# A change to a kernel

A Trainium2 kernel in raw Bass. Each change is traced through the code before it is run; then its result is given, and at the end why.

## The inputs

From the reference program:

~~~python
D_MODEL = 1024
BATCH = 1
SEQ = 256
DEPTH = 2
GRID_W = 64
CTX_LEN = 256
N_MIXERS = 4
EPS = 1e-6
ROPE_THETA = 10000.0
Q_BLOCK = 128
FNET_GROUPS = 8
FNET_GROUP_DIM = D_MODEL // FNET_GROUPS
DIFF_HEAD_DIM = 64
DIFF_HEADS = D_MODEL // (2 * DIFF_HEAD_DIM)
HGRN_EXPAND = 128
HGRN_HEADS = D_MODEL // HGRN_EXPAND
HGRN_HEAD_V = D_MODEL // HGRN_HEADS
HGRN_FORGET_DIM = HGRN_HEADS * HGRN_EXPAND
HGRN_CHUNK = 64
GQA_HEAD_DIM = 128
GQA_Q_HEADS = D_MODEL // GQA_HEAD_DIM
GQA_KV_HEADS = 2
GQA_GROUP = GQA_Q_HEADS // GQA_KV_HEADS
D_FF = -(-8 * D_MODEL // (3 * 256)) * 256
N_FNET_LAYERS = len(range(0, DEPTH, N_MIXERS))
N_DIFF_LAYERS = len(range(1, DEPTH, N_MIXERS))
N_HGRN_LAYERS = len(range(2, DEPTH, N_MIXERS))
N_GQA_LAYERS = len(range(3, DEPTH, N_MIXERS))
DEPTH_2 = 1
D_MIX = D_MODEL
D_LRU = D_MIX // 2
LRU_HEADS = 8
LRU_HEAD_DIM = D_LRU // LRU_HEADS
CONV_WIDTH = 4
LRU_C = 8.0
D_GLA = D_MIX - D_LRU
GLA_HEADS = 4
GLA_DV = D_GLA // GLA_HEADS
TOP_K = 2
def setup_inputs(seed=0):
    out = dict(first_inputs(seed))
    for name, value in second_inputs(seed + 1).items():
        if name != "x":
            out[name + "_2"] = value
    return out
def setup_inputs(seed=0):
    import zlib
    import numpy as np
    out = dict(_drawn_inputs(seed))
    spreads = {}
    factors = {'diff_q_gain': 3.458,
     'diff_k_gain': 4.78,
     'lru_br_2': 18.485,
     'lru_bi_2': 3.961,
     'gla_ba_2': 8.0,
     'b_coarse_2': 8.0,
     'b_fine_2': 8.0,
     'diff_subln_gain': 2.671}
    for name, (base, spread) in spreads.items():
        noise = np.random.default_rng([zlib.crc32(name.encode()), seed]).standard_normal(out[name].shape)
        drawn = base * np.exp(spread * noise) if base else spread * noise
        out[name] = __import__('jax').numpy.asarray(drawn.astype(out[name].dtype))
    for name, factor in factors.items():
        out[name] = (out[name] * factor).astype(out[name].dtype)
    return out
~~~

## The kernel

This version passes the check below. Parts that the changes do not touch are left out, as marked.

~~~python
import math
from contextlib import ExitStack
import numpy as np
import concourse.bass as bass
from concourse import mybir
F32 = mybir.dt.float32
F32R = mybir.dt.float32r
I32 = mybir.dt.int32
U32 = mybir.dt.uint32
ALU = mybir.AluOpType
ACT = mybir.ActivationFunctionType
AX = mybir.AxisListType.X
P = 128
D = 1024
KC = 8
L = 256
# ... lines 17 to 20 left out
NP = NE // 2
# ... lines 22 to 26 left out
SLOTS = 64
# ... lines 28 to 37 left out
NCON = 0
# ... lines 39 to 100 left out
UNITS = [x for b in range(4) for x in (("q", b, 0), ("k", b, 0), ("k", b, 1))]
TURNED = [u for u, x in enumerate(UNITS) if x[2] == 0]
def unit_block(u):
    what, b, _ = UNITS[u]
# ... lines 105 to 111 left out
    def at(self, *name):
        return self.sem, self.value[name]
    def up(self, *name):
        self.count += 1
        assert self.value[name] == self.count, name
        return self.sem, 1
    def end(self):
        return self.sem, self.total
# ... lines 120 to 122 left out
    def up(self):
        self.count += 1
        return self.sem, 1
    def now(self):
        return self.sem, self.count
def program(nc, wblk, cols_d, cons_d, small_d, wa2_d, xin_d, xnat_d, dft_d, rope_d, out_d):
    ctx = ExitStack()
    with ctx:
# ... lines 131 to 134 left out
        def signal(name, events):
            return Signal(sem(name), events)
        ring = sb("ring", [P, RING, BW])
        cols = sb("cols", [P, NCOL])
        cons = sb("cons", [P, NCON])
        small = sb("small", [P, NSM + 1024])
        wa2 = sb("wa2", [16, 256])
        xT = sb("xT", [P, KC, L2])
        rst = sb("rst", [P, 2, L2])
        tmp = sb("tmp", [P, 4, L2])
        mod = sb("mod", [P, 3, 96])
        amod = sb("amod", [P, 80])
        pick = sb("pick", [P, 2, 32])
        tiny = sb("tiny", [P, 256])
        lcol = sb("lcol", [P, 64])
        flag = sb("flag", [P, 1], I32)
        stage = []
        def own(name, shape, dt=F32):
            g = nc.sbuf_tensor(name, shape, dt)
            stage.append(g)
            return g.__enter__()
# ... lines 156 to 186 left out
        att = own("att", [P, 15872])
        give_back(2)
        ffn_memory(1)
        XH = (own("Hh2", [P, KC, L], F32R), own("Hl2", [P, KC, L], F32R))
        XM = (own("Mh", [P, KC, L], F32R), own("Ml", [P, KC, L], F32R))
        wls = own("wls", [P, 2, KC * 16], F32R)
# ... lines 193 to 198 stand in the diff
        hM = sb("hTm", [P, KC, L])
        Sw = sb("Sw", [P, 2, L], F32R)
        xg = sb("xg", [P, 2, KC, 256])
        hide_mem = own("hide", [P, 4096])
        give_back()
        h2 = [sb("h2hi", [P, 2, D], F32R), sb("h2lo", [P, 2, D], F32R)]
        Gs = sb("Gs", [P, 2, 2, 256], F32R)
# ... lines 206 to 208 left out
        bank = [twin[i // 2][:, (i % 2) * 512:(i % 2 + 1) * 512] for i in range(8)]
# ... lines 210 to 226 left out
        def col(name, i=0, n=1):
            a = CAT[name][0] + i
            return cols[:, a:a + n]
        def con(name):
            return cons[:, KAT[name][0]:KAT[name][1]]
        def sml(name):
            return small[:, SAT[name][0]:SAT[name][1]]
        def rop(name):
            return rope[:, RAT[name][0]:RAT[name][1]]
        def modcol(layer, s, chunk6, c):
            o = s * 48 + chunk6 * 8 + c
            return mod[:, layer, o:o + 1]
        eps = lcol[:, 60:61]
        ident, ones = con("ident"), con("ones")
        LAT, CX = (0, L), (L, L2)
        NORM_N = (L2, L2, L2, L, L, L, L)
        NORM_SQ = (None, chunks(FHID[0]), part(att, 0, KC, L2), part(att, 2048, KC, L), narrow(FHID[1]), sq5, xg[:, 0, :, :])
        NORM_STREAMS = ((LAT, CX), (LAT, CX), (LAT, CX), (LAT,), (LAT,), (LAT,), (LAT,))
        NORM_MOD = ((0, 0), (0, 3), (1, 0), (1, 3), (2, 0), (2, 3), None)
        NORM_GAIN = (("ng", 0), ("ng", 8), ("ng", 16), ("ng", 24), ("gmix", 0), ("gffn", 0), ("gfin", 0))
        NORM_A = {}
# ... lines 248 to 251 left out
        NORM_A[6, 0] = col("gfin", 0, 8)
        NORM_DST = (None, FH[0], AH, FH[1], XH, hM, hM)
# ... lines 254 to 302 left out
        for n, (layer, s) in enumerate(SETS):
            mine = [[("sum", n)]] if layer == 1 else [[(n, k)] for k in range(8)]
            mine[-1].append(("rows", n))
# ... lines 306 to 309 left out
        s_adat = signal("ada_columns", [(n,) for n in range(9)])
# ... lines 311 to 321 stand in the diff
        s_xsum = signal("token_squares", [(t,) for t in range(4)])
# ... lines 323 to 374 left out
        s_xa = signal("mixer_act", [("wlh",), ("lam",), ("in", 0), ("ge",), ("in", 1), ("e3",), ("e1",), ("e2",), ("e4",),
                                    ("wr", 0), ("wr", 1), ("wi", 0), ("wi", 1), ("ket",), ("th",), ("a2",), ("a",), ("in", 2), ("root",),
                                    ("in", 3), ("in", 8), ("oh", 0), ("oh", 1), ("oh", 2), ("oh", 3), ("lh", 0), ("lh", 1), ("lh", 2), ("lh", 3),
                                    ("groot",), ("in", 9), ("mh", 0), ("mh", 1)])
        s_xv = signal("mixer_dve", [("wll",), ("lam",), ("glr",), ("rate",), ("z",), ("gs",), ("cv", 0), ("cv", 1), ("gq",), ("gk",), ("gb",), ("cv", 2), ("cv", 3),
                                    ("gv", 0), ("qd",), ("kd",), ("gv", 1), ("la",), ("st", 0), ("st", 1), ("st", 2), ("u0",), ("u",)]
                      + [("sc", t2, h) for t2 in range(2) for h in range(4)] + [("scan", c) for c in range(4)] + [("ll", c) for c in range(4)]
# ... lines 382 to 394 stand in the diff
        s_fin = signal("final_added", [(c,) for c in range(KC)])
        r_gxp = signal("r_gathered", [(q, j) for q in range(8) for j in (1, 0, 3, 2)])
# ... lines 397 to 399 left out
        r_sel = signal("r_selected", [(q,) for q in range(8)])
        r_gxv = signal("r_gathered_dve", [(q, j) for q in range(8) for j in (0, 2)])
        r_gxa = signal("r_gathered_act", [(q, j) for q in range(8) for j in (1, 3)])
        r_sil = signal("r_gates", [(p,) for p in range(NP)])
        r_hid = signal("r_hidden", [(p,) for p in range(NP)])
        r_hidT = signal("r_hidden_turned", [(p,) for p in range(NP)])
        r_gw = signal("r_weights", [(p,) for p in range(NP)])
        r_sw = signal("r_weights_turned", [(p,) for p in range(NP)])
# ... lines 408 to 413 stand in the diff
# ... lines 414 to 490 left out
        wrt = sml("wrt").rearrange("p (k c) -> p k c", k=KC)
        iota, slot_row, tri = con("iota"), con("slot"), con("tri")
        comb = ms[:, 0:64].rearrange("p (t e) -> p t e", t=2)
        rk = ms[:, 64:128].rearrange("p (t e) -> p t e", t=2)
        rkm = ms[:, 128:192].rearrange("p (t e) -> p t e", t=2)
        asg = ms[:, 192:256].rearrange("p (t e) -> p t e", t=2)
        Gw = xT[:, 2:4, L:L2].rearrange("p j (t n) -> p j t n", t=2)
# ... lines 498 to 503 stand in the diff
        sg = flat_x[:, 640:2688].rearrange("p (j k n) -> p j k n", j=2, k=4)
# ... lines 505 to 512 stand in the diff
# ... lines 513 to 517 left out
        def sync(e):
# ... lines 519 to 524 left out
            def room(i):
# ... lines 526 to 530 left out
                elif i == 1:
                    e.wait_ge(*s_xp.end())
                    e.wait_ge(*s_xa.end())
                    e.wait_ge(*s_xv.end())
# ... lines 535 to 540 stand in the diff
# ... lines 541 to 543 left out
                elif i >= 0:
# ... lines 545 to 549 left out
                if n == 17:
                    e.dma_start(xT[:, :, :], xin_d).then_inc(s_x, 16)
# ... lines 552 to 554 left out
            for c in (0, 4):
# ... lines 556 to 565 stand in the diff
# ... lines 566 to 590 left out
            def sums(r, cs=range(KC)):
                n = NORM_N[r]
                out = bank[SUM_BANK[r]][:, 0:n]
                for c in cs:
                    if c % 2 and r < 6:
                        e.wait_ge(*s_sqv.at(r, c))
                    else:
                        e.wait_ge(*s_sqa.at(r, c))
# ... lines 599 to 604 stand in the diff
# ... lines 605 to 1060 left out
                mixer_out(b, range(4))
# ... lines 1062 to 1084 stand in the diff
            e.matmul(b[:, 0:NE], tri, asg[:, 0, :], start=True, stop=True)
            e.matmul(b[:, 32:64], ones, asg[:, 0, :], start=True, stop=False)
# ... lines 1087 to 1093 stand in the diff
                pe_routed(e)
# ... lines 1095 to 1122 stand in the diff
                e.wait_ge(*landed(tags[0]))
# ... lines 1124 to 1129 left out
            def gate_up(p):
                q, o = p // 2, 128 * (p % 2)
                lhs = lambda k, i: xg[:, q % 2, k, o + 64 * i:o + 64 * i + 64]
# ... lines 1133 to 1144 stand in the diff
                elif p:
                    e.wait_ge(*r_sw.at(14))
# ... lines 1147 to 1165 left out
            def scatter(p, half):
                e.wait_ge(*r_sw.at(p))
                for part_ in range(2):
                    e.wait_ge(*(r_ol if part_ else r_oh).at(p, half))
                    for c in range(4 * half, 4 * half + 4):
                        t = e.matmul(acc(c), osp[:, part_, c * P:(c + 1) * P], Sw[:, p % 2, :], start=p == 0 and part_ == 0 and c % 2 == 0,
                                     stop=p == NP - 1 and part_ == 1, skip_group_check=True)
# ... lines 1173 to 1180 stand in the diff
                    gate_up(p)
# ... lines 1182 to 1186 left out
                    spread(p)
# ... lines 1188 to 1197 stand in the diff
                for kh in range(2):
                    for i in range(2):
# ... lines 1200 to 1202 left out
                        for kk in range(4):
                            for f in range(4):
# ... lines 1205 to 1212 left out
                                t = e.matmul(bank[4 + 2 * i + f // 2][:, (f % 2) * L:(f % 2 + 1) * L], w[:, kk, f * P:(f + 1) * P],
                                             hM[:, 4 * kh + kk, 0:L], start=kh == 0 and kk == 0 and f % 2 == 0, stop=kh == 1 and kk == 3,
                                             skip_group_check=True)
                        t.then_inc(*s_rel.up(*tag))
            def up(p):
                for i in range(2):
                    x = 2 * p + i
                    e.wait_ge(*d_selv.at(x))
                    e.wait_ge(*d_cta.at("comb"))
                    if p:
                        e.wait_ge(*d_hid.at(2 * p - 2, 3))
                    e.matmul(bank[4 + i][:, 0:L], selb[0:NE, :], combT[0:NE, :], start=True, stop=True).then_inc(*d_selp.up(x))
                all_tokens(p, "eg")
                all_tokens(p, "eu")
# ... lines 1227 to 1247 left out
        def act(e):
# ... lines 1249 to 1264 left out
            def square(r, c, ready):
                n = NORM_N[r]
                ready(c)
                e.activation(NORM_SQ[r][:, c, 0:n], xT[:, c, 0:n], ACT.Square).then_inc(*s_sqa.up(r, c))
# ... lines 1269 to 1271 left out
            def root(r):
                n = NORM_N[r]
                e.wait_ge(*s_sum.at(r))
                e.activation(rst[:, 0, 0:n], bank[SUM_BANK[r]][:, 0:n], ACT.Sqrt, bias=eps, scale=1.0 / D).then_inc(*s_root.up(r))
            def high(r):
                layer, chunk6 = NORM_MOD[r]
                dst = NORM_DST[r] if r == 5 else NORM_DST[r][0]
                for c in range(KC):
                    for s, (a, b) in enumerate(NORM_STREAMS[r]):
                        if c == 0:
                            e.wait_ge(*modulated(layer, s, chunk6))
                        e.wait_ge(*s_ny.at(r, c, s))
                        e.activation(dst[:, c, a:b], NORM_SQ[r][:, c, a:b], ACT.Identity, bias=modcol(layer, s, chunk6, c)).then_inc(*s_nh.up(r, c, s))
# ... lines 1285 to 1538 left out
            for c in range(4):
                e.wait_ge(*s_xg.at("y", c))
                e.activation(XM[0][:, c, :], mix[:, c, :], ACT.Copy).then_inc(*s_xa.up("lh", c))
            split(4 * (BLK["wout", 0] + 1))
            e.wait_ge(*s_xp.at("gsum"))
            e.activation(groot, bank[6][:, 0:64].rearrange("p (j x) -> p x j", x=8)[:, 0, :], ACT.Sqrt, bias=eps, scale=1.0 / P).then_inc(*s_xa.up("groot"))
            split(4 * (BLK["wout", 1] + 1))
            project(9)
# ... lines 1547 to 1563 stand in the diff
                e.activation(tiny[:, o + 48:o + 52], tiny[:, o:o + 4], ACT.Exp, bias=tiny[:, o + 38:o + 39],
                             accum_out=tiny[:, o + 52:o + 53]).then_inc(*s_gexp.up(t2))
            for t2 in range(2):
# ... lines 1567 to 1572 stand in the diff
                act_routed(e)
            with e.Else():
# ... lines 1575 to 1586 stand in the diff
# ... lines 1587 to 1591 left out
# ... lines 1592 to 1599 stand in the diff
# ... lines 1600 to 1602 left out
# ... lines 1603 to 1610 stand in the diff
                for i in range(2):
# ... lines 1612 to 1615 left out
                    e.activation(wbc[:, i, :], bank[4 + i][:, 0:L], ACT.Copy).then_inc(*d_wbc.up(x))
# ... lines 1617 to 1623 left out
        def pool(e):
# ... lines 1625 to 1659 left out
            for u in range(12):
# ... lines 1661 to 1676 left out
                else:
                    gain = rop("kgain")[:, 0:128].rearrange("p (o n) -> p o n", o=1).to_broadcast([P, 4, 128])
# ... lines 1679 to 1701 left out
            for m in range(2):
                v2 = mix[:, 4 + 2 * m:6 + 2 * m, :]
                e.wait_ge(*s_xa.at("oh", 2 * m + 1))
# ... lines 1705 to 1710 stand in the diff
            e.wait_ge(*own_v.now())
            e.reciprocal(s, s).then_inc(*own_v.up())
            e.wait_ge(*own_v.now())
            e.tensor_tensor(s, s, x, ALU.mult).then_inc(*own_v.up())
            e.wait_ge(*own_v.now())
# ... lines 1716 to 1725 left out
        def dve(e):
# ... lines 1727 to 1759 left out
            def square(r, c, ready):
                n = NORM_N[r]
                ready(c)
                e.tensor_tensor(NORM_SQ[r][:, c, 0:n], xT[:, c, 0:n], xT[:, c, 0:n], ALU.mult).then_inc(*s_sqv.up(r, c))
# ... lines 1764 to 1766 left out
            def gains(r):
                layer, chunk6 = NORM_MOD[r]
                name, o = NORM_GAIN[r]
                for s in range(len(NORM_STREAMS[r])):
                    e.wait_ge(*modulated(layer, s, chunk6 + 1))
                    m = mod[:, layer, s * 48 + chunk6 * 8 + 8:s * 48 + chunk6 * 8 + 16]
                    t = e.scalar_tensor_tensor(NORM_A[r, s], m, 1.0, col(name, o, 8), ALU.add, ALU.mult)
                    if r:
                        t.then_inc(*own_v.up())
                if r == 0:
                    t.then_inc(*s_a0.up(0))
            def normed(r):
                n = NORM_N[r]
                e.wait_ge(*s_root.at(r))
                e.reciprocal(rst[:, 0, 0:n], rst[:, 0, 0:n]).then_inc(*own_v.up())
                e.wait_ge(*own_v.now())
                pair = 1 <= r < 5
                def low(c):
                    layer, chunk6 = NORM_MOD[r]
                    hi, lo = NORM_DST[r]
                    for s, (a, b) in enumerate(NORM_STREAMS[r]):
                        e.wait_ge(*s_nh.at(r, c, s))
                        e.scalar_tensor_tensor(lo[:, c, a:b], NORM_SQ[r][:, c, a:b], modcol(layer, s, chunk6, c), hi[:, c, a:b].bitcast(F32),
                                               ALU.add, ALU.subtract).then_inc(*s_nl.up(r, c, s))
                for c in range(KC):
                    for s, (a, b) in enumerate(NORM_STREAMS[r]):
                        y = (hM if r == 6 else NORM_SQ[r])[:, c, a:b]
                        e.scalar_tensor_tensor(y, xT[:, c, a:b], NORM_A[r, s][:, c:c + 1], rst[:, 0, a:b], ALU.mult, ALU.mult).then_inc(*s_ny.up(r, c, s))
                    if pair and c:
                        low(c - 1)
                if pair:
                    low(KC - 1)
# ... lines 1799 to 2169 left out
            def low_heads(pr):
                o2 = slice(4 + 2 * pr, 6 + 2 * pr)
                e.wait_ge(*s_xa.at("mh", pr))
                e.tensor_tensor(XM[1][:, o2, :], mix[:, o2, :], XM[0][:, o2, :].bitcast(F32), ALU.subtract).then_inc(*s_xv.up("ml", pr))
            factor(0)
            gated(0)
            factor(1)
# ... lines 2177 to 2195 stand in the diff
            def first_max(vals, n, m, eq, ix, oh):
                for t in both:
                    e.tensor_reduce(col_of(t, m), col_of(t, vals, n), AX, ALU.max).then_inc(*own_v.up())
# ... lines 2199 to 2201 left out
                for t in both:
                    e.wait_ge(own_v.sem, own_v.count - 1)
                    e.tensor_tensor(col_of(t, eq, n), col_of(t, eq, n), iota[:, 0:n], ALU.mult).then_inc(*own_v.up())
                for t in both:
                    e.wait_ge(own_v.sem, own_v.count - 1)
                    e.tensor_reduce(col_of(t, ix), col_of(t, eq, n), AX, ALU.min).then_inc(*own_v.up())
                for t in both:
# ... lines 2209 to 2216 stand in the diff
            for t in both:
                e.tensor_scalar(col_of(t, 38), col_of(t, 36), -1.0, None, ALU.mult).then_inc(*s_rv.up("m1", t))
            for t in both:
                e.tensor_scalar(col_of(t, 56, 8), col_of(t, 4, 8), col_of(t, 44), None, ALU.mult).then_inc(*own_v.up())
# ... lines 2221 to 2226 left out
            for t in both:
                e.wait_ge(own_v.sem, own_v.count - 1)
                e.scalar_tensor_tensor(col_of(t, 56, 8), col_of(t, 74, 8), -3.0e38, col_of(t, 56, 8), ALU.mult, ALU.add).then_inc(*own_v.up())
            e.wait_ge(*own_v.now())
            first_max(56, 8, 82, 66, 65, 84)
# ... lines 2232 to 2237 stand in the diff
                    r = e.tensor_scalar(asg[:, t, 8 * g:8 * g + 8], col_of(t, 108, 8), col_of(t, 44 + g), None, ALU.mult)
# ... lines 2239 to 2244 stand in the diff
            for t in both:
                e.wait_ge(*s_gexp.at(t))
                e.reciprocal(col_of(t, 53), col_of(t, 52)).then_inc(*own_v.up())
# ... lines 2248 to 2258 left out
            for t in both:
                e.wait_ge(own_v.sem, own_v.count - 1)
                e.scalar_tensor_tensor(col_of(t, 100, 8), col_of(t, 84, 8), col_of(t, 96), col_of(t, 100, 8), ALU.mult, ALU.add).then_inc(*own_v.up())
            for t in both:
                e.wait_ge(*own_v.now())
# ... lines 2264 to 2279 stand in the diff
            with e.Else():
                dve_dense(e)
            for c in range(KC):
                if c % 4 == 0:
# ... lines 2284 to 2300 stand in the diff
                for t2 in range(2):
                    for i in range(2):
                        x = 2 * p + i
# ... lines 2304 to 2318 stand in the diff
                        e.wait_ge(*r_trp.at(p - 1))
# ... lines 2320 to 2326 left out
                if p >= 1:
                    e.wait_ge(*r_gs.at(p - 1))
                    for half in range(2):
                        r = slice(half * 512, (half + 1) * 512)
                        e.wait_ge(*r_oh.at(p - 1, half))
                        if p >= 2:
                            e.wait_ge(*r_sc.at(p - 2, half))
# ... lines 2334 to 2343 stand in the diff
                for i in range(2):
# ... lines 2345 to 2347 left out
                    select(x)
                for i in range(2):
# ... lines 2350 to 2353 left out
                    for f in range(4):
                        dst = hide[:, p % 2, i, f, :]
# ... lines 2356 to 2361 left out
        def _(e):
            sync(e)
        @block.scalar
        def _(e):
            act(e)
        @block.vector
        def _(e):
            dve(e)
        @block.gpsimd
        def _(e):
            pool(e)
        @block.tensor
        def _(e):
# ... lines 2375 to 2464 left out
    for name, src in (("qgain", "diff_q_gain"), ("kgain", "diff_k_gain")):
# ... lines 2466 to 2473 left out
    puts("rbias", np.tile(np.concatenate([w["b_coarse_2"][0], w["b_fine_2"][0]])[None], (P, 1)))
# ... lines 2475 to 2477 left out
    for name, src in (("wr", "lru_wr_2"), ("wi", "lru_wi_2")):
# ... lines 2479 to 2483 left out
    cons, dft = constants()
# ... lines 2485 to 2492 left out
~~~

## The check

Each version is built for the chip and then run in the instruction-level simulator with its race detector on. The run must end, and the outputs must be finite and agree with the reference within bounds. A version can fail by a data race, a semaphore race, a deadlock, NaN or inf, wrong values, a read of memory that it has not written, or a refusal by the build. The simulator fills memory that was never written with NaN and refuses most reads of bytes that still belong to an earlier tile.

## Change 1, to the kernel above

~~~diff
--- before.py
+++ after.py
@@ -193,6 +193,7 @@
         mx = own("mx", [P, 14608])
         give_back(2)
         sq5 = own("squares5", [P, KC, L])
+        zM = own("scaled5", [P, KC, L])
         give_back()
         osp = own("outs", [P, 2, D], F32R)
         give_back()
@@ -311,11 +312,11 @@
         s_mod = signal("modulation", [(n, s) for n in range(9) for s in range(1 if n >= 6 else 2)])
         def modulated(layer, s, chunk6):
             return s_mod.at(3 * layer + chunk6 // 2, s)
-        s_sqa = signal("squares_act", [(r, c) for r in range(1, 6) for c in range(0, KC, 2)] + [(6, c) for c in range(KC)])
-        s_sqv = signal("squares_dve", [(r, c) for r in range(1, 6) for c in range(1, KC, 2)])
+        s_sqa = signal("squares_act", [(r, c) for r in range(1, 5) for c in range(0, KC, 2)] + [(6, c) for c in range(KC)])
+        s_sqv = signal("squares_dve", [(r, c) for r in range(1, 5) for c in range(1, KC, 2)] + [(5, c) for c in range(KC)])
         s_sum = signal("sums", [(r,) for r in range(1, 7)])
         s_root = signal("roots", [(r,) for r in range(1, 7)])
-        triples = [(r, c, s) for r in range(1, 7) for c in range(KC) for s in range(len(NORM_STREAMS[r]))]
+        triples = [(r, c, s) for r in (1, 2, 3, 4, 6) for c in range(KC) for s in range(len(NORM_STREAMS[r]))]
         s_ny = signal("normed", triples)
         s_nh = signal("normed_high", [t for t in triples if t[0] < 6])
         s_nl = signal("normed_low", [t for t in triples if 1 <= t[0] < 5])
@@ -382,13 +383,17 @@
                       + [("gdiag",), ("gm", 0), ("ml", 0), ("gm", 1), ("ml", 1)])
         s_xg = signal("mixer_pool", [("ke",), ("gx",)] + [("y", c) for c in range(4)] + [("osq", 0), ("osq", 1)])
         s_mxx = signal("mixer_added", [(c,) for c in range(KC)])
+        TURN = ((0, 0), (1, 0), (0, 1), (1, 1))
+        s_a5 = signal("router_gains", [("gain",), ("rows",), ("const",), ("rstd",)])
+        s_cr = signal("router_constant", [("cr",)])
+        s_z = signal("tokens_scaled", [(c,) for c in range(KC)])
         s_lg = signal("router_logits", [("lg",)])
-        s_htr = signal("tokens_turned", [(t2, q) for t2 in range(2) for q in range(2)])
-        s_hth = signal("tokens_high", [(t2, q) for t2 in range(2) for q in range(2)])
-        s_htl = signal("tokens_low", [(t2, q) for t2 in range(2) for q in range(2)])
+        s_htr = signal("tokens_turned", TURN)
+        s_hth = signal("tokens_high", TURN)
+        s_htl = signal("tokens_low", TURN)
         s_gexp = signal("group_exp", [(t2,) for t2 in range(2)])
         s_texp = signal("top_exp", [(t2,) for t2 in range(2)])
-        s_rv = signal("routing_dve", [("m1", 0), ("m1", 1), ("asg", 0), ("asg", 1), ("d", 0), ("d", 1), ("comb", 0), ("comb", 1), ("flag",), ("rkm",)])
+        s_rv = signal("routing_dve", [("m1", 0), ("m1", 1), ("asg", 0), ("asg", 1), ("d", 0), ("d", 1), ("rkm",), ("flag",), ("comb", 0), ("comb", 1)])
         s_rank = signal("ranks", [("rank",)])
         s_rel = signal("experts_used", MOE)
         s_done = signal("experts_done", [(0,), (1,)])
@@ -408,6 +413,10 @@
         r_gs = signal("r_slot_weights", [(p,) for p in range(NP)])
         r_oh = signal("r_out_high", [(p, half) for p in range(NP) for half in range(2)])
         r_ol = signal("r_out_low", [(p, half) for p in range(NP) for half in range(2)])
+        d_dg = signal("d_diagonals", [("dg",)])
+        d_bc = signal("d_factors", [("bc",)])
+        d_hy = signal("d_normed", [(c,) for c in range(KC)])
+        d_hm = signal("d_shifted", [(c,) for c in range(KC)])
         d_ct = signal("d_weights_pe", [(0,), (1,)])
         d_cta = signal("d_weights_act", [("comb",)])
         d_selv = signal("d_select", [(x,) for x in range(NE)])
@@ -498,6 +507,10 @@
         sgb, hrow = rst[:, 0, :], rst[:, 1, :]
         hidT = xT[:, 4:8, L:L2].rearrange("p k (j n) -> p j k n", j=2)
         gslot = tiny[:, 200:202]
+        A5 = NORM_A[5, 0]
+        wsum, crow, rstd = rst[:, 1, 0:36], rst[:, 1, 64:100], rst[:, 1, 128:130]
+        nrow = xg.rearrange("p a b c -> p (a b c)")[:, 0:2 * D].rearrange("p (t f) -> p t f", t=2)
+        TURN_BANK = {(0, 0): 6, (0, 1): 7, (1, 0): 3, (1, 1): 2}
         flat_x = xg.rearrange("p a b c -> p (a b c)")
         selb = flat_x[:, 0:P]
         wbc = flat_x[:, 128:640].rearrange("p (j n) -> p j n", j=2)
@@ -505,8 +518,11 @@
         hide = hide_mem.rearrange("p (a j k n) -> p a j k n", a=2, j=2, k=4)
         combT = flat_x[:, 2688:2944]
         def gathered_chunks(q, j):
-            c = 4 * (j // 2) + j % 2
-            return xg[:, q % 2, c:c + 3:2, :]
+            for i in range(2):
+                c = 4 * (j // 2) + 2 * i + j % 2
+                yield i, xg[:, q % 2, c, :], gather_bank(q, j)[:, i * L:(i + 1) * L], modcol(2, 0, 3, c)
+        def gather_bank(q, j):
+            return bank[(4 if j % 2 else 5) + (2 if q == 0 and j >= 2 else 0)]
         def expert_block(tag):
             return block_of(tag).rearrange("p (k c) -> p k c", k=4)
         def acc(c):
@@ -535,6 +551,7 @@
                     e.wait_ge(*s_xg.end())
                 elif FILL[i] == 4:
                     e.wait_ge(*s_mxx.end())
+                    e.wait_ge(*s_htr.end())
             for t in range(4):
                 e.dma_start(xnat[:, t, :], xnat_d[:, t, :]).then_inc(s_tile[t], 16)
             for n, tag in enumerate(STREAM):
@@ -556,10 +573,12 @@
                 e.wait_ge(*s_ny.at(6, c + 3, 0))
                 e.dma_start(out_d[:, c:c + 4, :], hM[:, c:c + 4, :]).then_inc(s_out, 16)
             e.wait_ge(s_out, 32)
+        def constants_only(e, n, b):
+            for _ in range(n):
+                e.matmul(bank[b][:, :], ones, cons[:, 0:512], start=True, stop=True)
         def pe(e):
             def warm(n, b):
-                for _ in range(n):
-                    e.matmul(bank[b][:, :], ones, cons[:, 0:512], start=True, stop=True)
+                constants_only(e, n, b)
             def ada_rows(n, ks):
                 layer, s = SETS[n]
                 for k in ks:
@@ -599,6 +618,26 @@
                     t = e.matmul(out, ones, NORM_SQ[r][:, c, 0:n], start=c == 0, stop=c == KC - 1)
                 if cs[-1] == KC - 1:
                     t.then_inc(*s_sum.up(r))
+            def router(cs):
+                for c in cs:
+                    e.wait_ge(*s_sqv.at(5, c))
+                    for t2 in range(2):
+                        t = e.matmul(bank[5][:, 128 + 8 * t2:136 + 8 * t2], sq5[:, c, t2 * P:(t2 + 1) * P], ones[:, 0:8], start=c == 0 and t2 == 0,
+                                     stop=c == KC - 1, skip_group_check=True)
+                    if c == KC - 1:
+                        t.then_inc(*s_sum.up(5))
+                    e.wait_ge(*s_z.at(c))
+                    for t2 in range(2):
+                        t = e.matmul(bank[4][:, t2 * 64:t2 * 64 + 36], zM[:, c, t2 * P:(t2 + 1) * P], wrt[:, c, :], start=c == 0 and t2 == 0,
+                                     stop=c == KC - 1, skip_group_check=True)
+                    if c == KC - 1:
+                        t.then_inc(*s_lg.up("lg"))
+            def turn_tokens(q):
+                for t2 in range(2):
+                    b = bank[TURN_BANK[t2, q]]
+                    for k in range(4):
+                        t = e.transpose(b[:, k * P:(k + 1) * P], zM[:, 4 * q + k, t2 * P:(t2 + 1) * P], ident)
+                    t.then_inc(*s_htr.up(t2, q))
             def parts(tag, k):
                 m = BLK[tag]
                 low_parts(e, m)
@@ -1062,23 +1101,19 @@
             warm(1, 3)
             for b in range(2):
                 mixer_out(b, range(4, KC))
+            e.wait_ge(*s_a5.at("rows"))
+            e.matmul(bank[7][:, 0:36], ones, wsum, start=True, stop=True).then_inc(*s_cr.up("cr"))
             mixer_out(2, range(KC))
-            sums(5, range(4))
+            router(range(4))
+            turn_tokens(0)
             mixer_out(3, range(KC))
-            sums(5, range(4, KC))
-            warm(3, 6)
-            for t2 in range(2):
-                for k in range(KC):
-                    e.wait_ge(*s_nh.at(5, k, 0))
-                    t = e.matmul(bank[4][:, t2 * 64:t2 * 64 + 36], hM[:, k, t2 * P:(t2 + 1) * P], wrt[:, k, :], start=k == 0, stop=k == KC - 1)
-            t.then_inc(*s_lg.up("lg"))
-            for t2 in range(2):
-                for q in range(2):
-                    b = bank[(6, 7, 3, 2)[2 * t2 + q]]
-                    for k in range(4):
-                        t = e.transpose(b[:, k * P:(k + 1) * P], hM[:, 4 * q + k, t2 * P:(t2 + 1) * P], ident)
-                    t.then_inc(*s_htr.up(t2, q))
-            warm(8, 1)
+            router(range(4, 6))
+            warm(2, 0)
+            router(range(6, KC))
+            e.wait_ge(*s_mxx.at(3))
+            e.wait_ge(*s_a5.at("const"))
+            turn_tokens(1)
+            warm(9, 1)
             e.wait_ge(*s_rv.at("asg", 1))
             e.wait_ge(*s_root.at(5))
             b = bank[5]
@@ -1087,7 +1122,9 @@
             e.matmul(b[:, 32:64], tri, asg[:, 1, :], start=False, stop=True)
             e.matmul(b[:, 64:96], ones, asg[:, 0, :], start=True, stop=False)
             e.matmul(b[:, 64:96], ones, asg[:, 1, :], start=False, stop=True).then_inc(*s_rank.up("rank"))
-            warm(5, 1)
+            warm(3, 1)
+            for j in (1, 0, 3, 2):
+                gather(e, 0, j)
             e.wait_ge(*s_rv.at("flag"))
             over = e.value_load(flag[0:1, 0:1], min_val=0, max_val=1)
             with e.If(over == 0):
@@ -1095,28 +1132,21 @@
             with e.Else():
                 pe_dense(e)
             sums(6)
+        def gather(e, q, j):
+            e.wait_ge(*r_sel.at(q))
+            if q == 0:
+                e.wait_ge(*(s_htl.at(1, 0) if j < 2 else s_htl.end()))
+            elif j % 2:
+                e.wait_ge(*r_hidT.at(2 * (q - 1) + j // 2))
+            else:
+                e.wait_ge(*r_sw.at(2 * (q - 1) + j // 2))
+            for i in range(2):
+                c = 4 * (j // 2) + 2 * i + j % 2
+                for n in range(4):
+                    t = e.matmul(gather_bank(q, j)[:, i * 256:(i + 1) * 256], h2[n % 2][:, n // 2, c * P:(c + 1) * P], Gs[:, q % 2, n // 2, :],
+                                 start=n == 0, stop=n == 3)
+            t.then_inc(*r_gxp.up(q, j))
         def pe_routed(e):
-            def gather(q, j):
-                b = 4 if j % 2 else 5
-                e.wait_ge(*r_sel.at(q))
-                if q == 0:
-                    if j == 1:
-                        e.wait_ge(*s_htl.end())
-                        e.wait_ge(*s_rv.at("rkm"))
-                    if j == 2:
-                        e.wait_ge(*r_gxv.at(0, 0))
-                    if j == 3:
-                        e.wait_ge(*r_gxa.at(0, 1))
-                elif j % 2:
-                    e.wait_ge(*r_hidT.at(2 * (q - 1) + j // 2))
-                else:
-                    e.wait_ge(*r_sw.at(2 * (q - 1) + j // 2))
-                for i in range(2):
-                    c = 4 * (j // 2) + 2 * i + j % 2
-                    for n in range(4):
-                        t = e.matmul(bank[b][:, i * 256:(i + 1) * 256], h2[n % 2][:, n // 2, c * P:(c + 1) * P], Gs[:, q % 2, n // 2, :],
-                                     start=n == 0, stop=n == 3)
-                t.then_inc(*r_gxp.up(q, j))
             def side_by_side(out, p, name, half, kcs, lhs, start, stop):
                 tags = [(name, 2 * p + i, half) for i in range(2)]
                 ws = [expert_block(tag) for tag in tags]
@@ -1133,12 +1163,14 @@
                 if 1 <= p < 15:
                     e.wait_ge(*r_gxa.at((p + 1) // 2, 1 if p % 2 else 3))
                 else:
-                    e.wait_ge(*(r_hidT.at(14) if p else r_gxa.at(0, 3)))
+                    e.wait_ge(*(r_hidT.at(14) if p else r_gxa.at(0, 1)))
                 if p == 0:
-                    e.wait_ge(*r_gxv.at(0, 2))
+                    e.wait_ge(*r_gxv.at(0, 0))
                 side_by_side(bank[4], p, "eg", 0, 0, lhs, True, False)
-                if p and p % 2 == 0:
+                if p % 2 == 0:
                     e.wait_ge(*r_gxv.at(q, 2))
+                if p == 0:
+                    e.wait_ge(*r_gxa.at(0, 3))
                 side_by_side(bank[4], p, "eg", 1, 4, lhs, False, True)
                 if 1 <= p < 15:
                     e.wait_ge(*r_gxv.at((p + 1) // 2, 0 if p % 2 else 2))
@@ -1173,8 +1205,6 @@
                 t.then_inc(*r_sc.up(p, half))
                 if p == NP - 1:
                     e.wait_ge(*r_sc.at(p, half)).then_inc(*s_done.up(half))
-            for j in (1, 0, 3, 2):
-                gather(0, j)
             for p in range(NP + 2):
                 q = p // 2
                 if p < NP:
@@ -1188,10 +1218,16 @@
                 if 1 <= p <= NP:
                     down(p - 1)
                 if q < 7:
-                    gather(q + 1, 2 * (p % 2) + 1)
-                    gather(q + 1, 2 * (p % 2))
+                    gather(e, q + 1, 2 * (p % 2) + 1)
+                    gather(e, q + 1, 2 * (p % 2))
+            constants_only(e, 8, 5)
         def pe_dense(e):
             s_rel.count = s_done.count = 0
+            e.wait_ge(*r_gxa.at(0, 3))
+            e.wait_ge(*r_gxv.at(0, 2))
+            e.wait_ge(*d_dg.at("dg"))
+            e.matmul(bank[7][:, 0:L], ones, rst[:, 0, 0:L], start=True, stop=True).then_inc(*d_bc.up("bc"))
+            e.wait_ge(*d_hm.end())
             for t2 in range(2):
                 e.transpose(bank[4][0:NE, t2 * P:(t2 + 1) * P], comb[:, t2, :], ident).then_inc(*d_ct.up(t2))
             def all_tokens(p, name):
@@ -1547,17 +1583,26 @@
             for pr in range(2):
                 e.wait_ge(*s_xv.at("gm", pr))
                 e.activation(XM[0][:, 4 + 2 * pr:6 + 2 * pr, :], mix[:, 4 + 2 * pr:6 + 2 * pr, :], ACT.Copy).then_inc(*s_xa.up("mh", pr))
+            e.activation(tiny[:, 204:205], eps, ACT.Sqrt)
+            def scaled(c):
+                e.wait_ge(*s_mxx.at(c))
+                e.activation(zM[:, c, :], xT[:, c, 0:L], ACT.Copy, scale=A5[:, c:c + 1]).then_inc(*s_z.up(c))
+            e.wait_ge(*s_a5.at("gain"))
             for b in range(4):
                 split(4 * (BLK["wout", b] + 2))
                 if b:
-                    square(5, 2 * b - 2, lambda c: e.wait_ge(*s_mxx.at(c)))
-            square(5, 6, lambda c: e.wait_ge(*s_mxx.at(c)))
-            root(5)
-            high(5)
-            for t2 in range(2):
-                for q in range(2):
-                    e.wait_ge(*s_htr.at(t2, q))
-                    e.activation(h2[0][:, t2, q * 512:(q + 1) * 512], bank[(6, 7, 3, 2)[2 * t2 + q]][:, :], ACT.Copy).then_inc(*s_hth.up(t2, q))
+                    scaled(2 * b - 2)
+                    scaled(2 * b - 1)
+            scaled(6)
+            scaled(7)
+            e.wait_ge(*s_sum.at(5))
+            e.activation(rstd, bank[5][:, 128:144].rearrange("p (t x) -> p x t", x=8)[:, 0, :], ACT.Sqrt, bias=eps, scale=1.0 / D).then_inc(*s_root.up(5))
+            e.wait_ge(*s_a5.at("rstd"))
+            for t2, q in TURN:
+                e.wait_ge(*s_htr.at(t2, q))
+                src, r = bank[TURN_BANK[t2, q]][:, :], slice(q * 512, (q + 1) * 512)
+                e.activation(nrow[:, t2, r], src, ACT.Copy, scale=rstd[:, t2:t2 + 1])
+                e.activation(h2[0][:, t2, r], src, ACT.Copy, scale=rstd[:, t2:t2 + 1]).then_inc(*s_hth.up(t2, q))
             for t2 in range(2):
                 o = 128 * t2
                 e.wait_ge(*s_rv.at("m1", t2))
@@ -1567,6 +1612,8 @@
                 o = 128 * t2
                 e.wait_ge(*s_rv.at("d", t2))
                 e.activation(tiny[:, o + 93:o + 94], tiny[:, o + 92:o + 93], ACT.Exp).then_inc(*s_texp.up(t2))
+            act_gathered(e, 0, 1)
+            act_gathered(e, 0, 3)
             e.wait_ge(*s_rv.at("flag"))
             over = e.value_load(flag[0:1, 0:1], min_val=0, max_val=1)
             with e.If(over == 0):
@@ -1575,12 +1622,12 @@
                 act_dense(e)
             squares(6, lambda c: e.wait_ge(*s_fin.at(c)), range(KC))
             root(6)
+        def act_gathered(e, q, j):
+            e.wait_ge(*r_gxp.at(q, j))
+            for i, dst, src, shift in gathered_chunks(q, j):
+                t = e.activation(dst, src, ACT.Identity, bias=shift)
+            t.then_inc(*r_gxa.up(q, j))
         def act_routed(e):
-            def gathered(q, j):
-                e.wait_ge(*r_gxp.at(q, j))
-                e.activation(gathered_chunks(q, j), bank[4][:, :].rearrange("p (a n) -> p a n", a=2), ACT.Copy).then_inc(*r_gxa.up(q, j))
-            gathered(0, 1)
-            gathered(0, 3)
             for p in range(NP + 1):
                 q = p // 2
                 if p < NP:
@@ -1592,8 +1639,6 @@
                     if p >= 2:
                         e.wait_ge(*s_rel.at("ed", 2 * p - 3, 1))
                     e.activation(hidT[:, p % 2, :, :], bank[4][:, :].rearrange("p (k n) -> p k n", k=4), ACT.Copy).then_inc(*r_hidT.up(p))
-                else:
-                    e.activation(tiny[:, 204:205], eps, ACT.Sqrt)
                 if 1 <= p <= NP:
                     e.wait_ge(*r_gs.at(p - 1))
                     for half in range(2):
@@ -1603,8 +1648,11 @@
                         e.activation(osp[:, 0, half * 512:(half + 1) * 512], bank[6 + half][:, :], ACT.Copy,
                                      scale=gslot[:, (p - 1) % 2:(p - 1) % 2 + 1]).then_inc(*r_oh.up(p - 1, half))
                 if q < 7:
-                    gathered(q + 1, 2 * (p % 2) + 1)
+                    act_gathered(e, q + 1, 2 * (p % 2) + 1)
         def act_dense(e):
+            for c in range(KC):
+                e.wait_ge(*d_hy.at(c))
+                e.activation(hM[:, c, :], hM[:, c, :], ACT.Identity, bias=modcol(2, 0, 3, c)).then_inc(*d_hm.up(c))
             e.wait_ge(*d_ct.at(1))
             e.activation(combT[0:NE, :], bank[4][0:NE, 0:L], ACT.Copy).then_inc(*d_cta.up("comb"))
             for p in range(NP):
@@ -1705,6 +1753,10 @@
                 e.wait_ge(*s_xv.at("kd"))
                 e.tensor_tensor(msq[:, 1 + m, :].rearrange("p (a b) -> p a b", a=2), v2, v2, ALU.mult).then_inc(*s_xg.up("osq", m))
             split(len(SPLIT))
+            for t2, q in TURN:
+                r = slice(q * 512, (q + 1) * 512)
+                e.wait_ge(*s_hth.at(t2, q))
+                e.tensor_tensor(h2[1][:, t2, r], nrow[:, t2, r], h2[0][:, t2, r].bitcast(F32), ALU.subtract).then_inc(*s_htl.up(t2, q))
         own_v = Chain(sem("dve_own"))
         def log1p_first(e, x, s, q):
             e.tensor_scalar(s, x, 2.0, None, ALU.add).then_inc(*own_v.up())
@@ -2177,19 +2229,26 @@
             low_heads(0)
             gated(1)
             low_heads(1)
+            e.wait_ge(*modulated(2, 0, 4))
+            e.scalar_tensor_tensor(A5, mod[:, 2, 32:40], 1.0, col("gffn", 0, 8), ALU.add, ALU.mult).then_inc(*s_a5.up("gain"))
+            e.wait_ge(*modulated(2, 0, 3))
+            e.tensor_scalar(wsum, wrt[:, 0, :], modcol(2, 0, 3, 0), None, ALU.mult).then_inc(*own_v.up())
+            for c in range(1, KC):
+                e.wait_ge(*own_v.now())
+                t = e.scalar_tensor_tensor(wsum, wrt[:, c, :], modcol(2, 0, 3, c), wsum, ALU.mult, ALU.add)
+                t.then_inc(*(own_v.up() if c < KC - 1 else s_a5.up("rows")))
             for b in range(4):
                 split(4 * (BLK["wout", b] + 2))
                 e.wait_ge(*s_wmm.at("wout", b))
                 for m in range(2):
                     added(s_mxx, 2, 2 * b + m, bank[WOUT_BANK[b]][:, m * L:(m + 1) * L])
-                square(5, 2 * b + 1, lambda c: e.wait_ge(*s_mxx.at(c)))
-            gains(5)
-            normed(5)
-            for t2 in range(2):
-                for q in range(2):
-                    e.wait_ge(*s_hth.at(t2, q))
-                    e.tensor_tensor(h2[1][:, t2, q * 512:(q + 1) * 512], bank[(6, 7, 3, 2)[2 * t2 + q]][:, :],
-                                    h2[0][:, t2, q * 512:(q + 1) * 512].bitcast(F32), ALU.subtract).then_inc(*s_htl.up(t2, q))
+                for m in range(2):
+                    square(5, 2 * b + m, lambda c: e.wait_ge(*s_mxx.at(c)))
+                if b == 2:
+                    e.wait_ge(*s_cr.at("cr"))
+                    e.tensor_tensor(crow, bank[7][:, 0:36], sml("rbias"), ALU.add).then_inc(*s_a5.up("const"))
+            e.wait_ge(*s_root.at(5))
+            e.reciprocal(rstd, rstd).then_inc(*s_a5.up("rstd"))
             def col_of(t2, a, n=1):
                 return tiny[:, 128 * t2 + a:128 * t2 + a + n]
             both = (0, 1)
@@ -2209,8 +2268,9 @@
                     e.wait_ge(own_v.sem, own_v.count - 1)
                     e.tensor_scalar(col_of(t, oh, n), iota[:, 0:n], col_of(t, ix), None, ALU.is_equal).then_inc(*own_v.up())
             e.wait_ge(*s_lg.at("lg"))
+            e.wait_ge(*s_a5.at("rstd"))
             for t in both:
-                e.tensor_tensor(col_of(t, 0, 36), bank[4][:, t * 64:t * 64 + 36], sml("rbias"), ALU.add).then_inc(*own_v.up())
+                e.scalar_tensor_tensor(col_of(t, 0, 36), bank[4][:, t * 64:t * 64 + 36], rstd[:, t:t + 1], crow, ALU.mult, ALU.add).then_inc(*own_v.up())
             e.wait_ge(*own_v.now())
             first_max(0, 4, 36, 40, 37, 44)
             e.wait_ge(*own_v.now())
@@ -2232,6 +2292,7 @@
             for t in both:
                 e.wait_ge(own_v.sem, own_v.count - 1)
                 e.tensor_tensor(col_of(t, 108, 8), col_of(t, 74, 8), col_of(t, 84, 8), ALU.add).then_inc(*own_v.up())
+            e.wait_ge(*s_htr.end())
             for t in both:
                 e.wait_ge(*own_v.now())
                 for g in range(4):
@@ -2239,6 +2300,19 @@
                 r.then_inc(*s_rv.up("asg", t))
             for t in both:
                 e.tensor_tensor(col_of(t, 92), col_of(t, 82), col_of(t, 64), ALU.subtract).then_inc(*s_rv.up("d", t))
+            e.wait_ge(*s_rank.at("rank"))
+            e.scalar_tensor_tensor(rk, bank[5][:, 0:64].rearrange("p (t e) -> p t e", t=2), 1.0, asg, ALU.add, ALU.mult).then_inc(*own_v.up())
+            e.wait_ge(*own_v.now())
+            e.tensor_scalar(rkm, rk, -1.0, None, ALU.add).then_inc(*s_rv.up("rkm"))
+            e.tensor_reduce(lcol[:, 61:62], bank[5][:, 64:96], AX, ALU.max).then_inc(*own_v.up())
+            e.wait_ge(*s_rv.at("rkm"))
+            dve_select(e, 0)
+            e.wait_ge(*own_v.now())
+            e.tensor_scalar(lcol[:, 62:63], lcol[:, 61:62], float(SLOTS), None, ALU.is_gt).then_inc(*own_v.up())
+            e.wait_ge(*own_v.now())
+            e.tensor_copy(flag[:, :], lcol[:, 62:63]).then_inc(*s_rv.up("flag"))
+            dve_gathered(e, 0, 0)
+            dve_gathered(e, 0, 2)
             for t in both:
                 e.wait_ge(*s_texp.at(t))
                 e.tensor_scalar(col_of(t, 94), col_of(t, 93), 1.0, None, ALU.add).then_inc(*own_v.up())
@@ -2264,16 +2338,7 @@
                 for g in range(4):
                     r = e.tensor_scalar(comb[:, t, 8 * g:8 * g + 8], col_of(t, 100, 8), col_of(t, 44 + g), None, ALU.mult)
                 r.then_inc(*s_rv.up("comb", t))
-            e.wait_ge(*s_rank.at("rank"))
-            e.tensor_reduce(lcol[:, 61:62], bank[5][:, 64:96], AX, ALU.max).then_inc(*own_v.up())
-            e.wait_ge(*own_v.now())
-            e.tensor_scalar(lcol[:, 62:63], lcol[:, 61:62], float(SLOTS), None, ALU.is_gt).then_inc(*own_v.up())
-            e.wait_ge(*own_v.now())
-            e.tensor_copy(flag[:, :], lcol[:, 62:63]).then_inc(*s_rv.up("flag"))
-            e.scalar_tensor_tensor(rk, bank[5][:, 0:64].rearrange("p (t e) -> p t e", t=2), 1.0, asg, ALU.add, ALU.mult).then_inc(*own_v.up())
-            e.wait_ge(*own_v.now())
-            e.tensor_scalar(rkm, rk, -1.0, None, ALU.add).then_inc(*s_rv.up("rkm"))
-            e.wait_ge(*s_rv.at("rkm"))
+            e.wait_ge(*s_rv.at("comb", 1))
             over = e.value_load(flag[0:1, 0:1], min_val=0, max_val=1)
             with e.If(over == 0):
                 dve_routed(e)
@@ -2284,17 +2349,19 @@
                     e.wait_ge(*s_done.at(c // 4))
                 e.scalar_tensor_tensor(xT[:, c, 0:L], acc(c), modcol(2, 0, 5, c), xT[:, c, 0:L], ALU.mult, ALU.add).then_inc(*s_fin.up(c))
             normed(6)
+        def dve_select(e, q):
+            if q >= 2:
+                e.wait_ge(*r_gxp.at(q - 2, 2))
+            for t2 in range(2):
+                for i in range(4):
+                    t = e.tensor_scalar(Gs[:, q % 2, t2, 64 * i:64 * i + 64], slot_row, rkm[:, t2, 4 * q + i:4 * q + i + 1], None, ALU.is_equal)
+            t.then_inc(*r_sel.up(q))
+        def dve_gathered(e, q, j):
+            e.wait_ge(*r_gxp.at(q, j))
+            for i, dst, src, shift in gathered_chunks(q, j):
+                t = e.tensor_scalar(dst, src, shift, None, ALU.add)
+            t.then_inc(*r_gxv.up(q, j))
         def dve_routed(e):
-            def select(q):
-                if q >= 2:
-                    e.wait_ge(*r_gxp.at(q - 2, 2))
-                for t2 in range(2):
-                    for i in range(4):
-                        t = e.tensor_scalar(Gs[:, q % 2, t2, 64 * i:64 * i + 64], slot_row, rkm[:, t2, 4 * q + i:4 * q + i + 1], None, ALU.is_equal)
-                t.then_inc(*r_sel.up(q))
-            def gathered(q, j):
-                e.wait_ge(*r_gxp.at(q, j))
-                e.tensor_copy(gathered_chunks(q, j), bank[5][:, :].rearrange("p (a n) -> p a n", a=2)).then_inc(*r_gxv.up(q, j))
             def slot_weights(p):
                 if p >= 2:
                     e.wait_ge(*r_spp.at(p - 2))
@@ -2304,15 +2371,12 @@
                         t = e.tensor_scalar(Gw[:, p % 2, t2, 64 * i:64 * i + 64], slot_row, rkm[:, t2, x:x + 1], comb[:, t2, x:x + 1],
                                             ALU.is_equal, ALU.mult)
                 t.then_inc(*r_gw.up(p))
-            select(0)
-            gathered(0, 0)
-            gathered(0, 2)
             slot_weights(0)
             for p in range(NP + 1):
                 q = p // 2
                 if p < NP:
                     if p % 2 == 0 and q < 7:
-                        select(q + 1)
+                        dve_select(e, q + 1)
                     e.wait_ge(*r_sil.at(p))
                     e.wait_ge(*s_rel.at("eu", 2 * p + 1, 1))
                     if p:
@@ -2334,10 +2398,16 @@
                         e.scalar_tensor_tensor(osp[:, 1, r], bank[6 + half][:, :], gslot[:, (p - 1) % 2:(p - 1) % 2 + 1], osp[:, 0, r].bitcast(F32),
                                                ALU.mult, ALU.subtract).then_inc(*r_ol.up(p - 1, half))
                 if q < 7:
-                    gathered(q + 1, 2 * (p % 2))
+                    dve_gathered(e, q + 1, 2 * (p % 2))
                 if p + 1 < NP:
                     slot_weights(p + 1)
         def dve_dense(e):
+            for t2 in range(2):
+                t = e.tensor_scalar(rst[:, 0, t2 * P:(t2 + 1) * P], ident, rstd[:, t2:t2 + 1], None, ALU.mult)
+            t.then_inc(*d_dg.up("dg"))
+            e.wait_ge(*d_bc.at("bc"))
+            for c in range(KC):
+                e.scalar_tensor_tensor(hM[:, c, :], xT[:, c, 0:L], A5[:, c:c + 1], bank[7][:, 0:L], ALU.mult, ALU.mult).then_inc(*d_hy.up(c))
             def select(x):
                 e.tensor_copy(selb[0:NE, :], ident[0:NE, x:x + 1].to_broadcast([NE, P])).then_inc(*d_selv.up(x))
             for p in range(NP):
~~~

### Trace

1. Hunks, in order.
 - Memory: adds `zM` (8 KiB per partition) after `sq5`.
 - Norm 5: its squares move to DVE (`s_sqv`), and `triples` loses r=5.
 - Signals: adds `TURN`, `s_a5`, `s_cr`, `s_z`; reorders `s_htr/s_hth/s_htl` and `s_rv`; adds `d_dg/d_bc/d_hy/d_hm`.
 - Views: `wsum/crow/rstd` in `rst[:,1]`; `nrow` over `xg`; `TURN_BANK`; `gathered_chunks` as a generator with a shift; `gather_bank` (4, 5, 6, 7).
 - Sync: one more wait, `s_htr.end()`.
 - PE: `router` (banks 4, 5), `turn_tokens` (6, 3, 7, 2), constant row (7), `gather` hoisted before the If, and a dense prelude.
 - ACT: `scaled`, root into `rstd`, `nrow` and `h2[0]` writes, hoisted gathers, dense shift.
 - Pool: the `h2[1]` subtraction.
 - DVE: gain, rows, constant, rstd, logits, rank and flag earlier, hoisted select and gathers, dense normalisation.

2. Signal orders, since `up` asserts them. `square(5, 2*b + m, ...)` gives c = 0,1 at b=0, 2,3 at b=1, 4,5 at b=2 and 6,7 at b=3, matching `(5, c)`. ACT does `scaled` 0,1 at b=1, 2,3 at b=2, 4,5 at b=3, then 6 and 7. PE turns (0,0),(1,0) in `turn_tokens(0)` and (0,1),(1,1) in `turn_tokens(1)`, which is `TURN`. DVE raises m1, asg, d, rkm, flag, comb, which is the new `s_rv`. `s_a5` is gain, rows, const (at b==2), rstd. No assert fires.

3. Does the early `e.wait_ge(*modulated(2, 0, 4))` stall? It names `s_mod` (8,0), and chunk 3 names (7,0). The PE lines from 1062 onward hold no `ada_rows`, so that PE work precedes the tail of wout; the printed DVE and ACT lines between do not produce it either. No cycle appears here.

4. Router arithmetic. z = x·A5, so the logit is rstd·(z·W) + shift·W + bias. `wsum` sums shift·W over the eight chunks with an `own_v` wait each trip; the matmul with `ones` sums over partitions; `crow` adds `rbias`. In bank 5 only c=0, t2=0 has start. The t2=1 columns then have clear bits and overwrite at c=0, as the Trainium skill's page on PSUM says for a later group on disjoint columns. Bank 4 works likewise. `rstd` takes columns 128 and 136, one per token half. The values agree with the old formula.

5. Progress. `router(range(4))` needs `s_z.at(3)`, made after ACT's b=2 split; this depends on wout 0 and 1, already issued by PE. Constant row: "rows" precedes the DVE adds, and PE reaches it after `mixer_out` 1. The new sync wait `s_htr.end()` depends on z and "const", neither of which needs a later fill in the printed lines. `gather(e, 0, j)` waits `r_sel.at(0)`, which DVE raises before "flag". No deadlock is visible.

6. PSUM reuse. Bank 4 for j=1 held logits, read by DVE before `r_sel`. Bank 5 for j=0 held ranks; the `rk` and `tensor_reduce` reads precede `dve_select(e, 0)`. Banks 6 and 7 for j=3 and 2 held turned tokens, read by ACT; `s_htl.end()` follows `s_hth.end()`. `turn_tokens(1)` waits "const" for bank 7 and `s_mxx.at(3)` before using bank 2. WOUT_BANK is left out, so `warm(2, 0)` and the banks 6 and 3 against wout stay undecided; the verdict does not use them.

7. Legality of the new Pool operands: `h2[1]`, `nrow` and `h2[0]` are all SBUF, which respects the rule that GpSimd cannot touch PSUM. ACT issues the `nrow` write immediately before the `h2[0]` write that carries `s_hth`; the skill calls the ScalarE queue strict FIFO. Pool then starts on a finished pair.

8. Who else uses the bytes of `nrow`? It is flat `xg` floats 0..2047, two rows of 1024: t2=0 is 0..1023, t2=1 is 1024..2047. The q=1 halves are 512..1023 and 1536..2047. The first gathers write `xg[:, q % 2, c, :]` with q=0, so chunk c is floats 256c..256c+255 of the very same region. For j=1, c is 1 and 3, hence 256..511 and 768..1023. For j=0, c is 0 and 2, hence 0..255 and 512..767.

9. Are those writes after Pool's reads? Pool reads `nrow[:, 0, 512:1024]` in its third trip, (0,1), and raises `s_htl` to 3 there. PE's guard is `e.wait_ge(*(s_htl.at(1, 0) if j < 2 else s_htl.end()))`. For j=1 and j=0 that asks only for 2, trips (0,0) and (1,0). This suffices for `h2`: chunks 0..3 are columns 0..511, the q=0 half. It does not cover trip (0,1).

10. Follow the writers. ACT runs `act_gathered(e, 0, 1)`, which waits `r_gxp.at(0, 1)` = 1, then writes floats 768..1023. DVE runs `dve_gathered(e, 0, 0)` after `r_gxp` 2, then writes 512..767. Both lie inside Pool's (0,1) read of 512..1023. Could another edge order them? PE gets there through asg, `s_root`, rank and `r_sel`. DVE's `s_htr.end()` is raised by PE, and ACT's `s_hth` is what Pool consumes, not what it completes. ACT's exponentials wait `s_rv` only. In the printed code Pool's third and fourth trips signal solely through `s_htl` 3 and 4, first awaited by PE for j=3, after j=1 and j=0 have been signalled. Neither ACT nor DVE awaits that before its first gather write.

11. Can the queues supply the order? Pool, ACT and DVE are independent engines. The skill's overview says they synchronise only through semaphores. Pool will usually finish long before the routing chain ends, so values would probably be right, but nothing orders the read before the write. For j=3 and j=2 the end count does cover everything.

12. Remaining places. `Gs` may lie over `zM`; the DVE wait `s_htr.end()` before asg covers that for PE's transposes. Empty slots now hold the shift rather than zero, but their slot weights are zero, so they stay finite and add nothing. The dense prelude waits `r_gxa`, `r_gxv`, then dg, bc, hy and hm in a chain that closes.

13. Ranking: the certain fault is the write-after-read on `xg`/`nrow`, ACT (chunk 3) and DVE (chunk 2) against Pool's (0,1) subtraction, met before the routed branch and on every input. Expected: the race detector reports it. The residual doubt is an edge in a line left out.

Verdict before the run: it fails with a data race (chance of passing: 12 in 100).

### Result

The version failed with a data race.

~~~text
RaceCondition: Single-core race (core 0)
WRITE(xg) without proper synchronization with prior op READ(xg) which is Pool instruction #181, but this WRITE is only synchronized with Pool instructions through #180.
Prior Instruction I-6769 :  PL TensorTensor wait:S[tokens_high]>=3 out=[dt.float32r@h2lo_set+512:[[2048, 128], [1, 512]]] in=[dt.float32@xg_set+512:[[4096, 128], [1, 512]], dt.float32@h2hi_set+512:[[2048, 128], [1, 512]]] op=AluOpType.subtract  update:S[tokens_low]++1
Current Instruction I-2487 : ACT Activation out=[dt.float32@xg_set+768:[[4096, 128], [1, 256]]] in=[dt.float32@twin2_set+256:[[1024, 128], [1, 256]], dt.float32@mod_set+219:[[288, 128], [1, 1]], 1, 0] func=ActivationFunctionType.Identity  update:S[r_gathered_act]++1
~~~

## Trying a fix

Steps 8 to 10 found it: Pool #181 is trip (0, 1), reading `nrow` from 512; ACT writes chunk 3 at 768, while `s_htl.at(1, 0)` covers only #180. The guard for j < 2 must count three, which also orders DVE's chunk 2; j = 2, 3 already wait for the end.

~~~diff
--- before.py
+++ after.py
@@ -1136,5 +1136,5 @@
             e.wait_ge(*r_sel.at(q))
             if q == 0:
-                e.wait_ge(*(s_htl.at(1, 0) if j < 2 else s_htl.end()))
+                e.wait_ge(*(s_htl.at(0, 1) if j < 2 else s_htl.end()))
             elif j % 2:
                 e.wait_ge(*r_hidT.at(2 * (q - 1) + j // 2))
~~~

The PE gather for j = 1 now follows Pool's third trip, and ACT and DVE reach their writes only through `r_gxp`. Chunks 0 to 3 lie in row t2 = 0, which trips (0, 0) and (0, 1) read. Both turns precede the gather on PE and ACT's copies await neither routing nor gathers, so no cycle arises. No space or count changes. A second race hidden in the overlays left out, or a value bound, is the remaining risk. Chance of passing: 84 in 100.

The patched version passed the check.

The run confirms that one more counted Pool trip lets the build and the simulator check pass; the patched version was not run on a chip. The patch cures the fault and undoes nothing of the change. It gives up an overlap: the matmuls for j = 1 and 0 could go beside Pool's third trip. By the printed code, waits for `s_htl.at(0, 1)` in front of ACT's and DVE's first gather writes would keep it; that form was not run.

## Why change 1 failed

A write must be ordered, directly or through a chain of semaphores, after another engine's earlier read of the same bytes. The rule comes from the code and the message. The Trainium skill's overview says engines synchronise only through semaphores and calls unsynchronised access a real hazard, so a chip is exposed too.

Before the change `nrow` did not exist, and the first gather waited for `s_htl.end()`.

The trace in hindsight. Steps 8 to 10 decided it and hold: chunk ranges, the guard's value and the missing edge.

Step 7 rested on queue order for "Pool then starts on a finished pair"; strict FIFO alone does not state completion. Step 12's "`Gs` may lie over `zM`" was a guess, and step 6 left the wout banks undecided. The patched version drew no complaint on any of these in the simulator.

Step 10 left out a pair: in the printed code DVE's chunk 2 write also lacked an order after ACT's own `nrow` write of (0,1). No run tested it alone. The patch orders it as well, since Pool's third trip waits for that `s_hth`.

To carry over. When a change puts scratch in a buffer that a later stage fills, and hoists that stage, check that each of its writes is ordered after the scratch's reads and writes of the same bytes, not only after the operands that the stage itself reads.
